# A change to a kernel

A Trainium2 kernel in raw Bass. Each change is traced through the code before it is run; then its result is given, and at the end why.

## The inputs

From the reference program:

~~~python
D_MODEL = 1024
BATCH = 1
SEQ = 1024
DEPTH = 1
DEC_BATCH = 1
DEC_SEQ = 64
PAST_LEN = 2048
CHUNK = 64
D_MIX = D_MODEL
POOL_WIDTH = D_MIX // 2
POOL_WINDOWS = (2, 4, 8, 16)
N_POOL_GROUPS = len(POOL_WINDOWS)
POOL_GROUP_W = POOL_WIDTH // N_POOL_GROUPS
POOL_HIST = max(POOL_WINDOWS) - 1
HEAD_DIM = 64
N_HEADS = (D_MIX - POOL_WIDTH) // HEAD_DIM
N_KV_HEADS = 2
GQ = N_HEADS // N_KV_HEADS
ATTN_WIDTH = N_HEADS * HEAD_DIM
KV_WIDTH = N_KV_HEADS * HEAD_DIM
IN_WIDTH = POOL_WIDTH + ATTN_WIDTH + 2 * KV_WIDTH
WINDOW = 128
PREV_CHUNKS = WINDOW // CHUNK
N_EXPERTS = 64
TOP_K = 6
N_EXPERT_GROUPS = 8
TOPK_GROUPS = 4
D_EXPERT = 256
D_SHARED = 256
ROUTED_SCALE = 2.5
EXPERT_BLOCK = 128
NORM_EPS = 1e-6
kernel_name = 'streaming_pool_swa_sink_moe'
_drawn_inputs = setup_inputs
def setup_inputs(seed: int = 0) -> dict:
    key = jax.random.key(seed)
    ks = jax.random.split(key, 24)
    def nrm(k, shape, scale):
        return jax.random.normal(k, shape, jnp.float32) * scale
    kv_rows = min(WINDOW, PAST_LEN)
    return {
        'x_prompt': nrm(ks[0], (BATCH, SEQ, D_MODEL), 1.0),
        'x_sample': nrm(ks[1], (DEC_BATCH, DEC_SEQ, D_MODEL), 1.0),
        'c_prompt': nrm(ks[2], (BATCH, D_MODEL), 1.0),
        'c_sample': nrm(ks[3], (DEC_BATCH, D_MODEL), 1.0),
        'state_pool': nrm(ks[4], (DEPTH, DEC_BATCH, POOL_HIST, POOL_WIDTH), 1.0),
        'cache_k': nrm(ks[5], (DEPTH, DEC_BATCH, kv_rows, N_KV_HEADS, HEAD_DIM), 1.0),
        'cache_v': nrm(ks[6], (DEPTH, DEC_BATCH, kv_rows, N_KV_HEADS, HEAD_DIM), 1.0),
        'w_ada': nrm(ks[7], (DEPTH, D_MODEL, 6 * D_MODEL), 0.5 * D_MODEL ** -0.5),
        'b_ada': nrm(ks[8], (DEPTH, 6 * D_MODEL), 0.02),
        'norm_gains': 1.0 + nrm(ks[9], (DEPTH, 4, D_MODEL), 0.05),
        'w_in': nrm(ks[10], (DEPTH, D_MODEL, IN_WIDTH), D_MODEL ** -0.5),
        'w_pool': nrm(ks[11], (DEPTH, N_POOL_GROUPS, POOL_GROUP_W, POOL_GROUP_W), POOL_GROUP_W ** -0.5),
        'pool_scale': 1.0 + nrm(ks[12], (DEPTH, POOL_WIDTH), 0.05),
        'attn_sinks': nrm(ks[13], (DEPTH, N_HEADS), 0.5),
        'w_out': nrm(ks[14], (DEPTH, D_MIX, D_MODEL), D_MIX ** -0.5),
        'w_router': nrm(ks[15], (DEPTH, D_MODEL, N_EXPERTS), D_MODEL ** -0.5),
        'router_bias': nrm(ks[16], (DEPTH, N_EXPERTS), 0.01),
        'w_gate': nrm(ks[17], (DEPTH, N_EXPERTS, D_MODEL, D_EXPERT), D_MODEL ** -0.5),
        'w_up': nrm(ks[18], (DEPTH, N_EXPERTS, D_MODEL, D_EXPERT), D_MODEL ** -0.5),
        'w_down': nrm(ks[19], (DEPTH, N_EXPERTS, D_EXPERT, D_MODEL), D_EXPERT ** -0.5),
        'ws_gate': nrm(ks[20], (DEPTH, D_MODEL, D_SHARED), D_MODEL ** -0.5),
        'ws_up': nrm(ks[21], (DEPTH, D_MODEL, D_SHARED), D_MODEL ** -0.5),
        'ws_down': nrm(ks[22], (DEPTH, D_SHARED, D_MODEL), D_SHARED ** -0.5),
    }
def setup_inputs(seed=0):
    import zlib
    import numpy as np
    out = dict(_drawn_inputs(seed))
    spreads = {}
    factors = {'attn_sinks': 8.0}
    for name, (base, spread) in spreads.items():
        noise = np.random.default_rng([zlib.crc32(name.encode()), seed]).standard_normal(out[name].shape)
        drawn = base * np.exp(spread * noise) if base else spread * noise
        out[name] = __import__('jax').numpy.asarray(drawn.astype(out[name].dtype))
    for name, factor in factors.items():
        out[name] = (out[name] * factor).astype(out[name].dtype)
    return out
~~~

## The kernel

This version passes the check below. Parts that the changes do not touch are left out, as marked.

~~~python
from contextlib import ExitStack
# ... lines 2 to 7 stand in the diff
ALU = mybir.AluOpType
ACT = mybir.ActivationFunctionType
AX = mybir.AxisListType
P = 128
D = 1024
KD = D // P
SEQ, DEC = 1024, 64
N = SEQ + DEC
NT = -(-N // P)
ROWS = [min(P, N - P * t) for t in range(NT)]
# ... lines 18 to 21 left out
HIST = max(WINDOWS) - 1
HD = 64
# ... lines 24 to 27 left out
NE, TOPK, EG, TOPG = 64, 6, 8, 4
DE = 256
KF = DE // P
SCALE_R = 2.5
EPS = 1e-6
MAX_TILES = -(-(N * TOPK + NE * P) // P)
GROUPS, GROUP = 7, 8
# ... lines 35 to 40 stand in the diff
US = HIST + SEQ
# ... lines 42 to 47 left out
def build(nc, x_prompt, x_sample, c_prompt, c_sample, state_pool, cache_k, cache_v, w_ada, b_ada,
# ... lines 49 to 51 left out
    with ExitStack() as ctx:
        def sb(name, shape, dt=F32):
            return ctx.enter_context(nc.sbuf_tensor(name, shape, dt))
# ... lines 55 to 65 stand in the diff
        a1 = sb("a1", [P, KD, 2])
        ident = sb("ident", [P, P])
# ... lines 68 to 81 left out
        ss2 = sb("ss2", [P, NT])
        r2 = sb("r2", [P, NT])
# ... lines 84 to 87 left out
        rbias = sb("rbias", [P, NE])
        wtab = sb("wtab", [P, TAB])
# ... lines 90 to 108 stand in the diff
               (at(0, KD * 512), at(WSLOT + KD * INW, KD * 512), at(WSLOT + KD * INW + KD * 512, KD * 512),
                tr_at(0, KD * 512))]
# ... lines 111 to 116 left out
        sF = WSLOT + KD * D
        tmpf = at(sF, D)
        junkf = at(sF + D, D)
# ... lines 120 to 122 left out
        vodd = at(3 * WSLOT + NG * UL, 8 * KV).rearrange("p (t n) -> p t n", n=KV)
        assert NG * UL + 8 * KV <= WSLOT
# ... lines 125 to 130 stand in the diff
            return at(at_g[0] - n, n)
# ... lines 132 to 155 stand in the diff
        stin, ckin, stg = s_buf(PW)[0:HIST, :], s_buf(KV), s_buf(P)[0:100, :]
        at_s[0] = 0
# ... lines 158 to 167 left out
        at_h = [0]
        def h_buf(n):
# ... lines 170 to 182 stand in the diff
        gs, gm, top8, ixf = small_g(EG), small_g(EG), small_g(8), small_g(8)
# ... lines 184 to 187 left out
        ps = ctx.enter_context(nc.psum_tensor("ps", [P, 8, 512], F32))
        def bank(b):
            return ps[:, b, :]
        def pair(b):
            return ps[:, b:b + 2, :].rearrange("p b n -> p (b n)")
# ... lines 193 to 197 left out
        bg_in = sem("bg_in")
# ... lines 199 to 205 stand in the diff
        stg_t = sem("stg_t")
# ... lines 207 to 229 left out
        stored = sem("stored")
# ... lines 231 to 252 left out
        x1_s = sem("x1_s")
        ssx_s = sem("ssx_s")
        msx_s = sem("msx_s")
        sqx_s = sem("sqx_s")
        h2a_s = sem("h2a_s")
        h2_s = sem("h2_s")
        h2_st = [sem(f"h2_st{b}") for b in range(2)]
        h2t_mm = sem("h2t_mm")
        h2t_s = sem("h2t_s")
# ... lines 262 to 267 stand in the diff
        sht_mm = sem("sht_mm")
        sht_s = sem("sht_s")
        shd_mm = sem("shd_mm")
# ... lines 271 to 273 left out
        rank_mm = sem("rank_mm")
# ... lines 275 to 291 stand in the diff
        y_in = [sem(f"y_in{t}") for t in range(NT)]
# ... lines 293 to 296 left out
        fin_s = [sem("fin_even"), sem("fin_odd")]
        def chained(eng, s):
            n = [0]
            def link(ins):
                n[0] += 1
                ins.then_inc(s, 1)
                eng.wait_ge(s, n[0])
            return link
        def rows_of(prompt, sample, t):
            return prompt[0, P * t:P * (t + 1), :] if t < SEQ // P else sample[0, :, :]
        ada_view = w_ada[0].rearrange("(k p) n -> p k n", p=P)
        gate_v = w_gate[0].rearrange("e (p k) n -> e p (k n)", k=KD)
        up_v = w_up[0].rearrange("e (p k) n -> e p (k n)", k=KD)
        down_v = w_down[0].rearrange("e (k p) n -> e p k n", p=P)
# ... lines 311 to 328 left out
        def evac_group(eng, n, kind, c, a, n_):
            src = bank(n % 4)
# ... lines 331 to 342 left out
            if c < 8:
                return copy(q[:, c - 4, a:a + n_], src[:, 0:n_])
# ... lines 345 to 350 stand in the diff
            with eng.Fori(0, GROUPS) as g:
                with eng.If(g * GROUP + NE <= last):
# ... lines 353 to 357 left out
        def _(sp):
# ... lines 359 to 376 left out
            for i, (v, kind, gain_row) in enumerate(VECS):
# ... lines 378 to 382 left out
                for k in range(KD):
# ... lines 384 to 386 left out
                    sp.dma_start(piece[m % PIECES], ada_view[:, k, D * v:D * (v + 1)]).then_inc(piece_in[m % PIECES], 16)
# ... lines 388 to 390 left out
            sp.dma_start(v_p[0, 0].rearrange("s h d -> s (h d)"), vt[:, 7, :]).then_inc(stored, 16)
            sp.dma_start(v_s[0, 0, DEC:WIN].rearrange("s h d -> s (h d)"), vt[0:DEC, 9, :]).then_inc(stored, 16)
            sp.wait_ge(proj_mm, N_PROJ)
            sp.dma_start(wo[:, 0:NG, :], w_out[0, 0:PW].rearrange("(k p) n -> p k n", p=P)).then_inc(w_out_s, 16)
            for h in range(2):
# ... lines 396 to 419 stand in the diff
            sp.wait_ge(h2t_mm, NT)
            sp.wait_ge(h2_st[0], 16 * ((NT + 1) // 2))
            sp.wait_ge(h2_st[1], 16 * (NT // 2))
            sp.wait_ge(h2_s, NT)
            load_expert(0, 1)
# ... lines 425 to 430 stand in the diff
            sp.wait_ge(tables, 1)
            load_expert(0, 2)
            sp.wait_ge(w_slot_s[0], 48)
            sp.sem_inc(w_ready, 1)
            sp.wait_ge(w_slot_s[1], 48)
            sp.sem_inc(w_ready, 1)
            sp.wait_ge(w_slot_s[2], 48)
            sp.sem_inc(w_ready, 1)
            with sp.Fori(1, NE // RING) as g:
                for s in range(RING):
                    last_of = sp.value_load(lasti[0:1, :].rearrange("a (g s) -> a s g", s=RING)[:, s, bass.ds(g - 1, 1)], min_val=0, max_val=MAX_TILES - 1)
                    sp.wait_ge(dn_mm, last_of + 1)
                    load_expert(g, s)
                    if s == 0:
                        sp.wait_ge(w_slot_s[RING - 1], g * 48)
                    else:
                        sp.wait_ge(w_slot_s[s - 1], g * 48 + 48)
# ... lines 448 to 460 stand in the diff
        def _(pool):
# ... lines 462 to 499 left out
            for n, (qc, _, _, _, _) in enumerate(CHUNKS):
                if n >= 2:
                    pool.wait_ge(sc_mm, n - 1)
                for h in range(2):
                    r = slice(64 * h, 64 * h + 64)
                    pool.tensor_copy(qbd[n % 2][r, :, r], q[r, :, qc:qc + CHUNK]).then_inc(qbd_s, 1)
# ... lines 506 to 514 stand in the diff
                    pool.wait_ge(h2t_mm, t - 1)
# ... lines 516 to 527 stand in the diff
            gather_bound, add_bound = pool.to_reg(N - 1), pool.to_reg(N + P - 1)
# ... lines 529 to 534 left out
            def scatter_add(i):
                pool.wait_ge(yw_s, i + 2)
                pool.sem_inc(pool_turn, 1)
# ... lines 538 to 547 stand in the diff
            last = pool.value_load(lasti[0:1, NE - 1:NE], min_val=NE - 1, max_val=MAX_TILES - 1)
# ... lines 549 to 554 stand in the diff
            tiles(pool, tile, last)
            scatter_add(last)
# ... lines 557 to 563 stand in the diff
            act.wait_ge(colv_s, 1)
# ... lines 565 to 567 left out
            for g in range(3):
                three = range(3 * g, 3 * g + 3)
                for t in three:
                    r = slice(0, ROWS[t])
                    act.wait_ge(x_in[t], 16)
# ... lines 573 to 602 left out
            def exps(n):
# ... lines 604 to 608 left out
                for j in range(NJ):
                    src = ps[:, 2 * (n % 2) + j // 2, 192 * (j % 2):192 * (j % 2) + nk]
                    ins = act.activation(probs[b][:, j, 0:nk], src, ACT.Exp, bias=small[:, b, 1, j:j + 1],
                                         scale=HD ** -0.5, accum_out=small[:, b, 4, j:j + 1])
# ... lines 613 to 627 left out
            def h2t_copy(t):
                act.wait_ge(h2t_mm, t + 1)
                act.activation(hT[:, :, P * t:P * t + ROWS[t]],
                               pair(4).rearrange("p (k n) -> p k n", k=KD)[:, :, 0:ROWS[t]], ACT.Copy).then_inc(h2t_s, 1)
            for t in range(NT):
# ... lines 633 to 635 left out
                    act.wait_ge(h2_s, t)
# ... lines 637 to 646 stand in the diff
            act.wait_ge(log_mm, NT)
# ... lines 648 to 653 stand in the diff
                if t >= 1:
                    act.wait_ge(sha_s, t)
                act.activation(sgs[r, :], bank(4)[r, 0:DE], ACT.Silu).then_inc(shs_s, 1)
# ... lines 657 to 695 stand in the diff
# ... lines 696 to 700 left out
        def _(dve):
# ... lines 702 to 823 left out
            for t in range(NT):
# ... lines 825 to 829 left out
                dve.scalar_tensor_tensor(tmpf[r, :], pair(2 * (t % 2))[r, :], r1[r, t:t + 1], rowsb[r, 0, c, :],
                                         ALU.mult, ALU.mult).then_inc(res_s, 1)
                dve.wait_ge(ssx_s, t + 1)
# ... lines 833 to 840 stand in the diff
# ... lines 841 to 848 left out
            half = NT * EG * EG
# ... lines 850 to 902 left out
            ef = score[0:1, 0:4, :].rearrange("p t e -> p (t e)")[:, 0:TAB]
            step = NT * NE * TOPK // NE
            for a in range(0, TAB, step):
                m = min(step, TAB - a)
                past = rtmp[0:1, :].bitcast(BF16)[:, 0:m * NE].rearrange("p (i e) -> p i e", e=NE)
# ... lines 908 to 914 stand in the diff
                e = dve.value_load(etab[0:1, bass.ds(i, 1)], min_val=0, max_val=NE - 1)
                dve.scalar_tensor_tensor(oh, pos[:, bass.ds(e, 1), :].rearrange("p a t -> p t a").to_broadcast([P, NT, P]),
                                         base[:, bass.ds(i, 1)], iota1[:, :].unsqueeze(1).to_broadcast([P, NT, P]),
                                         ALU.subtract, ALU.is_equal).then_inc(oh_s, 1)
            def slots(i):
# ... lines 920 to 922 left out
                dve.tensor_reduce(wtab[:, bass.ds(i, 1)], s[:, 2:5], AX.X, ALU.add).then_inc(dstep, 1)
                dve.wait_ge(dstep, 2 * i + 1)
                dve.tensor_scalar(sl[:, 1:2], sl[:, 0:1], 0.0, padcol[:, 0:1], ALU.is_equal, ALU.mult).then_inc(dstep, 1)
                dve.wait_ge(dstep, 2 * i + 2)
                dve.scalar_tensor_tensor(itab[:, bass.ds(i, 1)], sl[:, 0:1], -1.0, sl[:, 1:2], ALU.add, ALU.add)
                dve.scalar_tensor_tensor(idxg[:, 0:1], sl[:, 0:1], -1.0, sl[:, 1:2], ALU.add, ALU.add).then_inc(idx_s, 1)
# ... lines 929 to 964 stand in the diff
# ... lines 965 to 967 left out
                for t in range(3 * g, 3 * g + 3):
                    r, c = slice(0, ROWS[t]), t // (SEQ // P)
                    dve.scalar_tensor_tensor(y_t(t)[r, :], y_t(t)[r, :], r3[r, t:t + 1], rowsb[r, 3, c, :],
# ... lines 971 to 977 stand in the diff
# ... lines 978 to 1124 left out
            for t in range(NT + 1):
# ... lines 1126 to 1128 left out
                    h2_t(t - 1)
# ... lines 1130 to 1154 stand in the diff
                if t >= 1:
                    pe.wait_ge(shd_mm, t)
                for k in range(KF):
                    ins = pe.transpose(bank(5)[:, P * k:P * k + ROWS[t]], acts[r, P * k:P * (k + 1)], ident[r, r])
                ins.then_inc(sht_mm, 1)
# ... lines 1160 to 1166 stand in the diff
# ... lines 1167 to 1182 left out
            def x_t(i):
                pe.wait_ge(gathered, 16 * (i + 1))
# ... lines 1185 to 1215 stand in the diff
            last = pe.value_load(lasti[0:1, NE - 1:NE], min_val=NE - 1, max_val=MAX_TILES - 1)
            def tile(i):
# ... lines 1218 to 1222 left out
                pe.wait_ge(yw_s, i)
# ... lines 1224 to 1253 left out
~~~

## The check

Each version is built for the chip and then run in the instruction-level simulator with its race detector on. The run must end, and the outputs must be finite and agree with the reference within bounds. A version can fail by a data race, a semaphore race, a deadlock, NaN or inf, wrong values, a read of memory that it has not written, or a refusal by the build. The simulator fills memory that was never written with NaN and refuses most reads of bytes that still belong to an earlier tile. The race detector takes semaphore waits and drains, with what follows from them, as order. Queue order serves between TensorE's matmuls and transposes, except in the row-tile case below; on another engine it does not order a compute instruction's write after an earlier compute instruction's read, whatever the distance. It also counts as data races, when nothing orders them, two engines on one PSUM bank and 32-partition quadrant, reads included; two matmuls from different row tiles of one tiling mode into one bank and quadrant; and two Pool instructions in which different Q7 cores both read or both write the same 16 partitions, the cores being counted from each operand's start partition. A wait on an engine's compute instruction covers its earlier compute instructions. Most reads of SBUF or PSUM bytes last written under another tensor's name are refused, padding included.

## Change 1, to the kernel above

~~~diff
--- before.py
+++ after.py
@@ -2,6 +2,7 @@
 import concourse.bass as bass
 from concourse import mybir
 F32 = mybir.dt.float32
+F32R = mybir.dt.float32r
 BF16 = mybir.dt.bfloat16
 I32 = mybir.dt.int32
 U32 = mybir.dt.uint32
@@ -35,6 +36,8 @@
 assert NE + GROUPS * GROUP >= MAX_TILES
 TAB = NE + GROUPS * GROUP + 2
 RING = 4
+HIS = 2
+SBUF_AT = 16512
 PIECES = 4
 WSLOT = KD * 2 * DE + KF * D
 UL = HIST + SEQ + HIST + DEC
@@ -55,11 +58,23 @@
         def sem(name):
             return ctx.enter_context(nc.semaphore(name))
         h2_rows = nc.dram_tensor("h2_rows", (N, D), F32, kind="Internal").ap()
+        x1_rows = nc.dram_tensor("x1_rows", (N, D), F32, kind="Internal").ap()
         y_acc = nc.dram_tensor("y_acc", (N + P, D), F32, kind="Internal").ap()
-        x = sb("x", [P, NT, D])
-        rowsb = sb("rowsb", [P, 4, 2, D])
-        tr = sb("tr", [P, KD * N])
-        big = sb("big", [P, RING * WSLOT])
+        BIG, TR, XS, RW = RING * WSLOT, KD * N, NT * D, 4 * 2 * D
+        arena = sb("arena", [P, BIG + TR + XS + RW])
+        big = arena[:, 0:BIG]
+        tr = arena[:, BIG:BIG + TR]
+        xs = arena[:, BIG + TR:BIG + TR + XS]
+        rowsb = arena[:, BIG + TR + XS:BIG + TR + XS + RW].rearrange("p (a c n) -> p a c n", a=4, c=2)
+        def f32r_at(name, where, n):
+            return nc.alloc_sbuf_tensor_at(name, [P, n], F32R, offset=SBUF_AT + 4 * where)
+        lor = f32r_at("lo_ring", 0, BIG)
+        hi_gu = f32r_at("hi_gate_up", BIG + TR, (HIS - 1) * WSLOT + 2 * KD * DE)
+        hi_dn = f32r_at("hi_down", BIG + TR + 2 * KD * DE, (HIS - 1) * WSLOT + KF * D)
+        MAT = KD * DE
+        raw = [nc.alloc_sbuf_tensor_at(f"raw{m}", [P, (RING - 1) * WSLOT + MAT], F32, offset=SBUF_AT + 4 * MAT * m)
+               for m in range(3)]
+        assert WSLOT == 3 * MAT
         colv = sb("colv", [P, 100])
         sil = sb("sil", [P, KD, 2])
         mods = sb("mods", [P, 2 * KD, 2])
@@ -90,19 +105,23 @@
         itab = sb("itab", [P, TAB])
         idxg = sb("idxg", [P, 1], I32)
         idxs = sb("idxs", [P, 1], I32)
+        wcol = sb("wcol", [P, 1])
         sl = sb("sl", [P, 4])
         etab = sb("etab", [1, TAB], I32)
+        ftab = sb("ftab", [1, TAB], I32)
         lasti = sb("lasti", [1, NE], I32)
         hT = tr[:, :].rearrange("p (k n) -> p k n", k=KD)
         def tr_at(at, n):
             return tr[:, at:at + n]
         xg = tr_at(0, D)
-        xT = tr_at(D, D).rearrange("p (k n) -> p k n", k=KD)
-        yw = tr_at(2 * D, D)
-        oh = tr_at(3 * D, NT * P // 2).bitcast(BF16).rearrange("p (t s) -> p t s", t=NT)
-        sg = tr_at(4 * D, DE)
-        act_m = tr_at(4 * D + DE, DE)
-        actT_m = tr_at(4 * D + 2 * DE, DE).rearrange("p (k n) -> p k n", k=KF)
+        yw = tr_at(D, D)
+        oh = tr_at(2 * D, NT * P // 2).bitcast(BF16).rearrange("p (t s) -> p t s", t=NT)
+        sg = tr_at(3 * D, DE)
+        act_m = tr_at(3 * D + DE, DE)
+        def f32r_tiles(name, where, k):
+            return f32r_at(name, where, k * P)[:, :].rearrange("p (k n) -> p k n", k=k)
+        xTh, xTl = f32r_tiles("xTh", BIG + 4 * D, KD), f32r_tiles("xTl", BIG + 5 * D, KD)
+        aTh, aTl = f32r_tiles("aTh", BIG + 6 * D, KF), f32r_tiles("aTl", BIG + 6 * D + DE, KF)
         def at(a, n):
             return big[:, a:a + n]
         ada = [a_.rearrange("p (k n) -> p k n", k=KD) for a_ in
@@ -125,6 +144,8 @@
         wpool = at(vat + 10 * KV, NG * P).rearrange("p (g n) -> p g n", g=NG)
         assert vat + 10 * KV + NG * P <= 3 * WSLOT
         at_g = [2 * WSLOT]
+        Xh, Xl = f32r_tiles("Xh", sF + 2 * D, KD), f32r_tiles("Xl", sF + 3 * D, KD)
+        aTsh, aTsl = f32r_tiles("aTsh", BIG + TR + WSLOT, KF), f32r_tiles("aTsl", BIG + TR + WSLOT + DE, KF)
         def g_buf(n):
             at_g[0] += n
             assert at_g[0] <= sF + 2 * D
@@ -132,24 +153,21 @@
         shy = [g_buf(D), g_buf(D)]
         sgs, ups, acts = g_buf(DE), g_buf(DE), g_buf(DE)
         actTs = g_buf(KF * P).rearrange("p (k n) -> p k n", k=KF)
-        def wslot(s):
-            return at(WSLOT * s, WSLOT)
-        wsh = wslot(3)
-        def gate_up(w):
-            return w[:, 0:KD * 2 * DE].rearrange("p (m k n) -> p m k n", m=2, k=KD)
-        def down(w):
-            return w[:, KD * 2 * DE:WSLOT].rearrange("p (k n) -> p k n", k=KF)
+        def x1_t(t):
+            return at(D * t, D)
         def y_t(t):
-            return at(D * t, D)
+            return at(2 * WSLOT + D * t, D)
+        def xf(t):
+            return xs[:, WSLOT + D * (t % 3):WSLOT + D * (t % 3 + 1)]
+        assert WSLOT + 3 * D <= XS
         xb = [rowsb[:, 1 + b // 2, b % 2, :] for b in range(6)]
         rowsb_flat = rowsb[:, :, :, :].rearrange("p a c n -> p (a c n)")
         mrow = rowsb_flat[0:2, 0:2 * D]
-        scr = x[:, :, :].rearrange("p t n -> p (t n)")
         at_s = [0]
         def s_buf(n):
             at_s[0] += n
             assert at_s[0] <= NT * D
-            return scr[:, at_s[0] - n:at_s[0]]
+            return xs[:, at_s[0] - n:at_s[0]]
         piece = [s_buf(D) for _ in range(PIECES)]
         acc = [s_buf(D), s_buf(D)]
         brow, grow = s_buf(D), s_buf(D)
@@ -170,13 +188,14 @@
             at_h[0] += n
             assert at_h[0] <= 3 * 2 * D
             return hb[:, at_h[0] - n:at_h[0]]
+        score = h_buf(NT * NE).rearrange("p (t e) -> p t e", t=NT)
+        rtmp = h_buf(NT * NE * TOPK // 2)
+        g8 = rtmp[:, 2 * NT * NE:3 * NT * NE].rearrange("p (t g n) -> p t g n", t=NT, g=EG)
+        sel = h_buf(NT * NE).rearrange("p (t e) -> p t e", t=NT)
+        at_h[0] = HIS * WSLOT - XS
         wp = h_buf(NT * NE * 5 // 2).bitcast(BF16).rearrange("p (t e c) -> p t e c", t=NT, e=NE)
         pos = h_buf(NT * NE).rearrange("p (e t) -> p e t", t=NT)
-        score = h_buf(NT * NE).rearrange("p (t e) -> p t e", t=NT)
-        rtmp = h_buf(NT * NE * TOPK // 2)
-        sel = h_buf(NT * NE).rearrange("p (t e) -> p t e", t=NT)
         mask = h_buf(NT * NE).rearrange("p (t e) -> p t e", t=NT)
-        g8 = h_buf(NT * EG * 8).rearrange("p (t g n) -> p t g n", t=NT, g=EG)
         def small_g(n, k=NT):
             return g_buf(n * k).rearrange("p (t n) -> p t n", t=k)
         maskb = g_buf(NT * NE // 2).bitcast(BF16).rearrange("p (t e) -> p t e", t=NT)
@@ -199,7 +218,6 @@
         acc_s = sem("acc_s")
         mrow_s = sem("mrow_s")
         mcol_mm = sem("mcol_mm")
-        xr_in = [sem(f"xr_in{t}") for t in range(NT)]
         x_in = [sem(f"x_in{t}") for t in range(NT)]
         w_in_s = [sem(f"w_in_s{b}") for b in range(3)]
         w_out_s = sem("w_out_s")
@@ -262,6 +280,12 @@
         log_mm = sem("log_mm")
         score_s = sem("score_s")
         wsh_s = sem("wsh_s")
+        wsh_hi = sem("wsh_hi")
+        wsh_lo = sem("wsh_lo")
+        xh_s = sem("xh_s")
+        xl_s = sem("xl_s")
+        ath_s = sem("ath_s")
+        x1_st = [sem(f"x1_st{b}") for b in range(3)]
         shg_mm = sem("shg_mm")
         shs_s = sem("shs_s")
         sha_s = sem("sha_s")
@@ -275,17 +299,25 @@
         tables = sem("tables")
         w_slot_s = [sem(f"w_slot{s}") for s in range(RING)]
         w_ready = sem("w_ready")
+        round_gu = sem("round_gu")
+        round_d = sem("round_d")
+        lo_g = sem("lo_g")
+        lo_u = sem("lo_u")
+        lo_d = sem("lo_d")
         oh_s = sem("oh_s")
         slot_mm = sem("slot_mm")
         idx_s = sem("idx_s")
         gathered = sem("gathered")
         xt_mm = sem("xt_mm")
         xt_s = sem("xt_s")
+        xtl_s = sem("xtl_s")
         gu_mm = sem("gu_mm")
         silu_s = sem("silu_s")
         act_s = sem("act_s")
         at_mm = sem("at_mm")
         at_s = sem("at_s")
+        atl_s = sem("atl_s")
+        slot_col = sem("slot_col")
         dn_mm = sem("dn_mm")
         yw_s = sem("yw_s")
         added = sem("added")
@@ -345,6 +377,24 @@
             to = a if a < SEQ else SEQ + WIN
             return copy(kT[:, to:to + n_], src[:, 0:n_])
         NCH = len(CHUNKS)
+        def raw_of(e, m):
+            return raw[m][:, bass.ds((e & (RING - 1)) * WSLOT, MAT)]
+        def lo_of(e, m, n=1):
+            return lor[:, bass.ds((e & (RING - 1)) * WSLOT + m * MAT, n * MAT)]
+        def hi_of(e, m, n=1):
+            if m == 2:
+                return hi_dn[:, bass.ds((e & (HIS - 1)) * WSLOT, MAT)]
+            return hi_gu[:, bass.ds((e & (HIS - 1)) * WSLOT + m * MAT, n * MAT)]
+        def split_rest(eng, e, m):
+            return eng.tensor_tensor(lo_of(e, m), raw_of(e, m), hi_of(e, m).bitcast(F32), ALU.subtract)
+        def raw_at(m, s):
+            return raw[m][:, s * WSLOT:s * WSLOT + MAT]
+        def sh_raw(m):
+            return raw_at(m, 3)
+        def sh_lo(m):
+            return lor[:, 3 * WSLOT + m * MAT:3 * WSLOT + (m + 1) * MAT]
+        def sh_hi(m):
+            return hi_dn[:, 0:MAT] if m == 2 else hi_gu[:, m * MAT:(m + 1) * MAT]
         def tiles(eng, tile, last):
             with eng.Fori(1, NE) as i:
                 tile(i)
@@ -396,24 +446,27 @@
                 src = w_out[0, PW + 256 * h:PW + 256 * (h + 1)].rearrange("(j d) n -> d j n", d=HD)
                 sp.dma_start(wo[64 * h:64 * h + 64, NG:NG + NJ, :], src).then_inc(w_out_s, 16)
             def load_expert(g, s):
-                w = gate_up(wslot(s))
-                def of(v):
-                    return v.rearrange("(g s) p n -> s g p n", s=RING)[s, bass.ds(g, 1)].rearrange("a p n -> (a p) n")
-                sp.dma_start(w[:, 0].rearrange("p k n -> p (k n)"), of(gate_v)).then_inc(w_slot_s[s], 16)
-                sp.dma_start(w[:, 1].rearrange("p k n -> p (k n)"), of(up_v)).then_inc(w_slot_s[s], 16)
-                d = down_v.rearrange("(g s) p k n -> s g p k n", s=RING)[s, bass.ds(g, 1)]
-                sp.dma_start(down(wslot(s)), d.rearrange("a p k n -> (a p) k n"))\
-                  .then_inc(w_slot_s[s], 16)
+                for m, v in enumerate((gate_v, up_v)):
+                    src = v.rearrange("(g s) p n -> s g p n", s=RING)[s, bass.ds(g, 1)].rearrange("a p n -> (a p) n")
+                    sp.dma_start(raw_at(m, s), src).then_inc(w_slot_s[s], 16)
+                src = down_v.rearrange("(g s) p k n -> s g p k n", s=RING)[s, bass.ds(g, 1)].rearrange("a p k n -> (a p) k n")
+                sp.dma_start(raw_at(2, s).rearrange("p (k n) -> p k n", k=KF), src).then_inc(w_slot_s[s], 16)
             sp.wait_ge(pv_mm, NCH)
             sp.wait_ge(outs_st, 64)
-            for t in range(NT):
-                sp.dma_start(x[0:ROWS[t], t, :], rows_of(x_prompt, x_sample, t)).then_inc(xr_in[t], 16)
-            gu = gate_up(wsh)
-            sp.dma_start(gu[:, 0].rearrange("p k n -> p (k n)"), ws_gate[0].rearrange("(p k) n -> p (k n)", k=KD)).then_inc(wsh_s, 16)
-            sp.dma_start(gu[:, 1].rearrange("p k n -> p (k n)"), ws_up[0].rearrange("(p k) n -> p (k n)", k=KD)).then_inc(wsh_s, 16)
-            sp.dma_start(down(wsh), ws_down[0].rearrange("(k p) n -> p k n", p=P)).then_inc(wsh_s, 16)
+            for t in range(3):
+                sp.dma_start(xf(t)[0:ROWS[t], :], rows_of(x_prompt, x_sample, t)).then_inc(x_in[t], 16)
+            sp.dma_start(raw_at(0, 3), ws_gate[0].rearrange("(p k) n -> p (k n)", k=KD)).then_inc(wsh_s, 16)
+            sp.dma_start(raw_at(1, 3), ws_up[0].rearrange("(p k) n -> p (k n)", k=KD)).then_inc(wsh_s, 16)
+            sp.dma_start(raw_at(2, 3).rearrange("p (k n) -> p k n", k=KF), ws_down[0].rearrange("(k p) n -> p k n", p=P)).then_inc(wsh_s, 16)
             load_expert(0, 0)
             for t in range(NT):
+                sp.wait_ge(x1_s, t + 1)
+                sp.dma_start(x1_rows[P * t:P * t + ROWS[t], :], xf(t)[0:ROWS[t], :]).then_inc(x1_st[t % 3], 16)
+                if 1 <= t < NT - 2:
+                    u_ = t + 2
+                    sp.wait_ge(x1_st[u_ % 3], 16 * (u_ // 3))
+                    sp.wait_ge(h2a_s, t)
+                    sp.dma_start(xf(u_)[0:ROWS[u_], :], rows_of(x_prompt, x_sample, u_)).then_inc(x_in[u_], 16)
                 sp.wait_ge(h2_s, t + 1)
                 sp.dma_start(h2_rows[P * t:P * t + ROWS[t], :], h2p[t % 2][0:ROWS[t], :]).then_inc(h2_st[t % 2], 16)
             sp.wait_ge(mix_mm, NT)
@@ -425,6 +478,7 @@
             for t in range(NT):
                 sp.wait_ge(shy_s, t + 1)
                 sp.dma_start(y_acc[P * t:P * t + ROWS[t], :], shy[t % 2][0:ROWS[t], :]).then_inc(shy_st[t % 2], 16)
+            sp.wait_ge(shd_mm, NT)
             load_expert(0, 3)
             for b in range(2):
                 sp.wait_ge(shy_st[b], 16 * ((NT + 1 - b) // 2))
@@ -448,13 +502,19 @@
                     sp.sem_inc(w_ready, 1)
             sp.wait_ge(w_slot_s[RING - 1], 48 * NE // RING)
             sp.sem_inc(w_ready, 1)
+            for t in range(NT):
+                if D * t % WSLOT == 0:
+                    e = NE - RING + D * t // WSLOT
+                    last_of = sp.value_load(lasti[0:1, e:e + 1], min_val=e, max_val=MAX_TILES - 1)
+                    sp.wait_ge(dn_mm, last_of + 1)
+                sp.dma_start(x1_t(t)[0:ROWS[t], :], x1_rows[P * t:P * t + ROWS[t], :]).then_inc(y_in[t], 16)
             last = sp.value_load(lasti[0:1, NE - 1:NE], min_val=NE - 1, max_val=MAX_TILES - 1)
             sp.wait_ge(added, 16 * (last + 2))
             for t in range(NT):
                 sp.dma_start(y_t(t)[0:ROWS[t], :], y_acc[P * t:P * t + ROWS[t], :]).then_inc(y_in[t], 16)
             for t in range(NT):
                 sp.wait_ge(fin_s[t % 2], t // 2 + 1)
-                sp.dma_start(rows_of(y_prompt, y_sample, t), x[0:ROWS[t], t, :]).then_inc(stored, 16)
+                sp.dma_start(rows_of(y_prompt, y_sample, t), x1_t(t)[0:ROWS[t], :]).then_inc(stored, 16)
             sp.wait_ge(stored, 16 * (2 + NT))
             sp.wait_ge(pool_st, 32)
         @block.gpsimd
@@ -506,9 +566,9 @@
                     pool.wait_ge(qbd_s, 2 * n + h + 1)
             for t in range(NT):
                 r, c = slice(0, ROWS[t]), t // (SEQ // P)
-                pool.wait_ge(xr_in[t], 16)
+                pool.wait_ge(x_in[t], 32)
                 pool.wait_ge(res_s, t + 1)
-                pool.tensor_tensor(x[r, t, :], x[r, t, :], tmpf[r, :], ALU.add).then_inc(x1_s, 1)
+                pool.tensor_tensor(xf(t)[r, :], xf(t)[r, :], tmpf[r, :], ALU.add).then_inc(x1_s, 1)
                 pool.wait_ge(h2a_s, t + 1)
                 if t >= 2:
                     pool.wait_ge(h2_st[t % 2], 16 * (t // 2))
@@ -516,12 +576,31 @@
                 pool.tensor_tensor(h2p[t % 2][r, :].rearrange("p (k q) -> p q k", k=KD),
                                    junkf[r, :].rearrange("p (q k) -> p q k", k=KD),
                                    rowsb[r, 2, c, :].rearrange("p (q k) -> p q k", k=KD), ALU.add).then_inc(h2_s, 1)
-            for t in range(NT):
+                if t == 5:
+                    pool.wait_ge(wsh_hi, 2)
+                    pool.tensor_tensor(sh_lo(1), sh_raw(1), sh_hi(1).bitcast(F32), ALU.subtract).then_inc(wsh_lo, 1)
+            def rest(out, of, hi):
+                return pool.tensor_tensor(out, of, hi.bitcast(F32), ALU.subtract)
+            def sh_x(t):
+                r = slice(0, ROWS[t])
+                pool.wait_ge(xh_s, t + 1)
+                rest(Xl[:, :, r], hT[:, :, P * t:P * t + ROWS[t]], Xh[:, :, r]).then_inc(xl_s, 1)
+            def sh_act(t):
+                r = slice(0, ROWS[t])
+                pool.wait_ge(ath_s, t + 1)
+                rest(aTsl[:, :, r], actTs[:, :, r], aTsh[:, :, r]).then_inc(sht_s, 1)
+            sh_x(0)
+            for t in range(NT):
+                r = slice(0, ROWS[t])
+                if t >= 1:
+                    sh_act(t - 1)
                 pool.wait_ge(shs_s, 2 * (t + 1))
                 if t >= 1:
                     pool.wait_ge(sht_mm, t)
-                pool.tensor_tensor(acts[0:ROWS[t], :], sgs[0:ROWS[t], :], ups[0:ROWS[t], :], ALU.mult)\
-                    .then_inc(sha_s, 1)
+                pool.tensor_tensor(acts[r, :], sgs[r, :], ups[r, :], ALU.mult).then_inc(sha_s, 1)
+                if t + 1 < NT:
+                    sh_x(t + 1)
+            sh_act(NT - 1)
             for b in range(2):
                 pool.wait_ge(shy_st[b], 16 * ((NT + 1 - b) // 2))
             pool.wait_ge(added, 16)
@@ -538,10 +617,15 @@
                 pool.indirect_dma_start(out=y_acc, out_offset=bass.IndirectOffsetOnAxis(ap=idxs[:, 0:1], axis=0),
                                         in_=yw, in_offset=None, bounds_check=add_bound,
                                         compute_op=ALU.add).then_inc(added, 16)
+            def up_rest(e):
+                pool.wait_ge(round_gu, 2 * e + 2)
+                split_rest(pool, e, 1).then_inc(lo_u, 1)
             pool.wait_ge(shd_mm, NT)
             pool.memset(xg, 0.0).then_inc(uz_s, 1)
             pool.wait_ge(uz_s, 3)
             gather(0)
+            up_rest(0)
+            up_rest(1)
             pool.wait_ge(xt_mm, 1)
             gather(1)
             pool.wait_ge(tables, 1)
@@ -549,6 +633,10 @@
             pool.wait_ge(xt_mm, 2)
             gather(2)
             def tile(i):
+                f = pool.value_load(ftab[0:1, bass.ds(i, 1)], min_val=0, max_val=2)
+                e = pool.value_load(etab[0:1, bass.ds(i, 1)], min_val=0, max_val=NE - 1)
+                with pool.If(f > 1):
+                    up_rest(e + 1)
                 pool.wait_ge(xt_mm, i + 2)
                 gather(i + 2)
                 scatter_add(i - 1)
@@ -557,7 +645,7 @@
             for t in range(0, NT, 2):
                 r = slice(0, ROWS[t])
                 pool.wait_ge(fin_g, t + 1)
-                pool.tensor_tensor(x[r, t, :], x[r, t, :], y_t(t)[r, :], ALU.add).then_inc(fin_s[0], 1)
+                pool.tensor_tensor(x1_t(t)[r, :], x1_t(t)[r, :], y_t(t)[r, :], ALU.add).then_inc(fin_s[0], 1)
         @block.scalar
         def _(act):
             link = chained(act, achain)
@@ -637,10 +725,13 @@
                 act.activation(junkf[r, :], pair(2 * (t % 2))[r, :], ACT.Square, accum_out=ss1[r, t:t + 1]).then_inc(ssm_s, 1)
                 if t >= 1:
                     h2t_copy(t - 1)
+                if 3 <= t < 6:
+                    act.wait_ge(wsh_s, 48)
+                    act.activation(sh_hi(t - 3), sh_raw(t - 3), ACT.Copy).then_inc(wsh_hi, 1)
                 act.wait_ge(msm_s, t + 1)
                 act.activation(r1[r, t:t + 1], ss1[r, t:t + 1], ACT.Sqrt).then_inc(sqm_s, 1)
                 act.wait_ge(x1_s, t + 1)
-                act.activation(junkf[r, :], x[r, t, :], ACT.Square, accum_out=ss2[r, t:t + 1]).then_inc(ssx_s, 1)
+                act.activation(junkf[r, :], xf(t)[r, :], ACT.Square, accum_out=ss2[r, t:t + 1]).then_inc(ssx_s, 1)
                 act.wait_ge(msx_s, t + 1)
                 act.activation(r2[r, t:t + 1], ss2[r, t:t + 1], ACT.Sqrt).then_inc(sqx_s, 1)
             h2t_copy(NT - 1)
@@ -648,6 +739,12 @@
             act.wait_ge(misc_ev, 3)
             act.activation(score[:, 0:8, :], bank(6).rearrange("p (t e) -> p t e", e=NE), ACT.Sigmoid)
             act.activation(score[0:DEC, 8, :], bank(7)[0:DEC, 0:NE], ACT.Sigmoid).then_inc(score_s, 1)
+            def round_x(t):
+                r = slice(0, ROWS[t])
+                if t >= 1:
+                    act.wait_ge(shg_mm, t)
+                    act.wait_ge(xl_s, t)
+                act.activation(Xh[:, :, r], hT[:, :, P * t:P * t + ROWS[t]], ACT.Copy).then_inc(xh_s, 1)
             def sh_silu(t):
                 r = slice(0, ROWS[t])
                 act.wait_ge(shg_mm, t + 1)
@@ -657,39 +754,79 @@
                 act.activation(ups[r, :], bank(4)[r, DE:2 * DE], ACT.Copy).then_inc(shs_s, 1)
             def sh_tail(t):
                 r = slice(0, ROWS[t])
-                act.wait_ge(sht_mm, t + 1)
-                act.activation(actTs[:, :, r], bank(5)[:, 0:DE].rearrange("p (k n) -> p k n", k=KF)[:, :, r], ACT.Copy)\
-                    .then_inc(sht_s, 1)
                 act.wait_ge(shd_mm, t + 1)
                 if t >= 2:
                     act.wait_ge(shy_st[t % 2], 16 * (t // 2))
                 act.activation(shy[t % 2][r, :], pair(0)[r, :], ACT.Copy).then_inc(shy_s, 1)
-            for t in range(NT):
+            def at_copy(t):
+                r = slice(0, ROWS[t])
+                act.wait_ge(sht_mm, t + 1)
+                src = bank(5)[:, 0:DE].rearrange("p (k n) -> p k n", k=KF)[:, :, r]
+                act.activation(actTs[:, :, r], src, ACT.Copy)
+                act.activation(aTsh[:, :, r], src, ACT.Copy).then_inc(ath_s, 1)
+            act.wait_ge(h2_st[0], 16 * ((NT + 1) // 2))
+            act.wait_ge(h2_st[1], 16 * (NT // 2))
+            for b in range(3):
+                act.wait_ge(x1_st[b], 16 * 3)
+            round_x(0)
+            for t in range(NT):
+                if t >= 1:
+                    at_copy(t - 1)
                 sh_silu(t)
+                if t + 1 < NT:
+                    round_x(t + 1)
                 if t >= 1:
                     sh_tail(t - 1)
+            at_copy(NT - 1)
             sh_tail(NT - 1)
+            def round_gate_up(e):
+                act.wait_ge(w_ready, e + 1)
+                for m in range(2):
+                    act.activation(hi_of(e, m), raw_of(e, m), ACT.Copy).then_inc(round_gu, 1)
+            def round_down(e):
+                act.activation(hi_of(e, 2), raw_of(e, 2), ACT.Copy).then_inc(round_d, 1)
             def xt_copy(i):
                 act.wait_ge(xt_mm, i + 1)
-                act.activation(xT, pair(0).rearrange("p (k n) -> p k n", k=KD), ACT.Copy).then_inc(xt_s, 1)
+                act.activation(xTh, pair(0).rearrange("p (k n) -> p k n", k=KD), ACT.Copy).then_inc(xt_s, 1)
             def silu_of(i):
                 act.wait_ge(gu_mm, i + 1)
                 act.activation(sg, bank(4)[:, 0:DE], ACT.Silu).then_inc(silu_s, 1)
+            def at_copy(i):
+                act.wait_ge(at_mm, i + 1)
+                act.activation(aTh, bank(5)[:, 0:DE].rearrange("p (k n) -> p k n", k=KF), ACT.Copy).then_inc(at_s, 1)
+            def y_of(i):
+                act.wait_ge(slot_col, i + 1)
+                act.wait_ge(dn_mm, i + 1)
+                act.activation(yw, pair(2), ACT.Copy, scale=wcol[:, 0:1]).then_inc(yw_s, 1)
+            act.wait_ge(tables, 1)
+            act.wait_ge(shd_mm, NT)
+            round_gate_up(0)
             xt_copy(0)
+            round_gate_up(1)
+            round_down(0)
             silu_of(0)
             xt_copy(1)
-            act.wait_ge(tables, 1)
             last = act.value_load(lasti[0:1, NE - 1:NE], min_val=NE - 1, max_val=MAX_TILES - 1)
             def tile(i):
+                f = act.value_load(ftab[0:1, bass.ds(i, 1)], min_val=0, max_val=2)
+                e = act.value_load(etab[0:1, bass.ds(i, 1)], min_val=0, max_val=NE - 1)
+                at_copy(i - 1)
+                with act.If(f > 1):
+                    round_gate_up(e + 1)
+                with act.If(f > 0):
+                    round_down(e)
                 act.wait_ge(gu_mm, i + 1)
                 act.wait_ge(act_s, i)
                 act.activation(sg, bank(4)[:, 0:DE], ACT.Silu).then_inc(silu_s, 1)
                 xt_copy(i + 1)
+                y_of(i - 1)
             tiles(act, tile, last)
+            at_copy(last)
+            y_of(last)
             for g in range(3):
                 for t in range(3 * g, 3 * g + 3):
                     r = slice(0, ROWS[t])
-                    act.wait_ge(y_in[t], 16)
+                    act.wait_ge(y_in[t], 32)
                     ins = act.activation(pair(4)[r, :], y_t(t)[r, :], ACT.Square, accum_out=ss3[r, t:t + 1])
                     if t < 3 * g + 2:
                         link(ins)
@@ -833,8 +970,12 @@
                 mean_eps(ss2[r, t:t + 1]).then_inc(msx_s, 1)
                 dve.wait_ge(sqx_s, t + 1)
                 link(dve.reciprocal(r2[r, t:t + 1], r2[r, t:t + 1]))
-                dve.scalar_tensor_tensor(junkf[r, :], x[r, t, :], r2[r, t:t + 1], rowsb[r, 1, c, :],
+                dve.scalar_tensor_tensor(junkf[r, :], xf(t)[r, :], r2[r, t:t + 1], rowsb[r, 1, c, :],
                                          ALU.mult, ALU.mult).then_inc(h2a_s, 1)
+                if t in (4, 6):
+                    m = t - 4
+                    dve.wait_ge(wsh_hi, m + 1)
+                    dve.tensor_tensor(sh_lo(m), sh_raw(m), sh_hi(m).bitcast(F32), ALU.subtract).then_inc(wsh_lo, 1)
             dve.wait_ge(h2_s, NT)
             dve.wait_ge(log_mm, NT)
             dve.memset(score[:, 8, :], 0.0).then_inc(misc_ev, 2)
@@ -908,7 +1049,13 @@
                 link(dve.tensor_tensor(past, cnt[0:1, :].unsqueeze(1).to_broadcast([1, m, NE]),
                                        base[0:1, a:a + m].unsqueeze(2).to_broadcast([1, m, NE]), ALU.is_le))
                 link(dve.tensor_reduce(ef[:, a:a + m], past, AX.X, ALU.add))
-            dve.tensor_scalar(etab[:, :], ef, float(NE - 1), None, ALU.min).then_inc(tables, 1)
+            link(dve.tensor_scalar(ef, ef, float(NE - 1), None, ALU.min))
+            first = rtmp[0:1, 0:TAB]
+            link(dve.memset(first[:, 0:1], 1.0))
+            link(dve.tensor_tensor(first[:, 1:TAB], ef[:, 1:TAB], ef[:, 0:TAB - 1], ALU.is_gt))
+            link(dve.tensor_scalar(rtmp[0:1, TAB:2 * TAB], ef, float(NE - 1), 1.0, ALU.is_lt, ALU.add))
+            dve.tensor_tensor(ftab[:, :], first, rtmp[0:1, TAB:2 * TAB], ALU.mult)
+            dve.tensor_copy(etab[:, :], ef).then_inc(tables, 1)
             dve.wait_ge(tables, 1)
             dve.wait_ge(shd_mm, NT)
             def one_hot(i):
@@ -929,36 +1076,58 @@
             def act_of(i):
                 dve.wait_ge(silu_s, i + 1)
                 dve.tensor_tensor(act_m, sg, bank(4)[:, DE:2 * DE], ALU.mult).then_inc(act_s, 1)
-            def at_copy(i):
-                dve.wait_ge(at_mm, i + 1)
-                dve.tensor_copy(actT_m, bank(5)[:, 0:DE].rearrange("p (k n) -> p k n", k=KF)).then_inc(at_s, 1)
-            def y_of(i):
-                dve.wait_ge(dn_mm, i + 1)
-                dve.tensor_copy(idxs[:, 0:1], itab[:, bass.ds(i, 1)])
-                dve.tensor_scalar(yw, pair(2), wtab[:, bass.ds(i, 1)], None, ALU.mult).then_inc(yw_s, 1)
+            def gate_rest(e):
+                dve.wait_ge(round_gu, 2 * e + 1)
+                split_rest(dve, e, 0).then_inc(lo_g, 1)
+            def down_rest(e):
+                dve.wait_ge(round_d, e + 1)
+                split_rest(dve, e, 2).then_inc(lo_d, 1)
+            def xt_rest(i):
+                dve.wait_ge(xt_s, i + 1)
+                dve.tensor_tensor(xTl, pair(0).rearrange("p (k n) -> p k n", k=KD), xTh.bitcast(F32), ALU.subtract)\
+                    .then_inc(xtl_s, 1)
+            def at_rest(i):
+                dve.wait_ge(at_s, i + 1)
+                dve.tensor_tensor(aTl, bank(5)[:, 0:DE].rearrange("p (k n) -> p k n", k=KF), aTh.bitcast(F32), ALU.subtract)\
+                    .then_inc(atl_s, 1)
+            def slot_columns(i):
+                dve.tensor_copy(wcol[:, 0:1], wtab[:, bass.ds(i, 1)])
+                dve.tensor_copy(idxs[:, 0:1], itab[:, bass.ds(i, 1)]).then_inc(slot_col, 1)
             dve.sem_inc(yw_s, 1)
             one_hot(0)
             slots(0)
+            gate_rest(0)
+            xt_rest(0)
             one_hot(1)
             dve.wait_ge(gathered, 16)
             slots(1)
+            gate_rest(1)
+            down_rest(0)
             one_hot(2)
             act_of(0)
+            xt_rest(1)
             dve.wait_ge(gathered, 32)
             slots(2)
             last = dve.value_load(lasti[0:1, NE - 1:NE], min_val=NE - 1, max_val=MAX_TILES - 1)
             def tile(i):
-                at_copy(i - 1)
+                f = dve.value_load(ftab[0:1, bass.ds(i, 1)], min_val=0, max_val=2)
+                e = dve.value_load(etab[0:1, bass.ds(i, 1)], min_val=0, max_val=NE - 1)
+                at_rest(i - 1)
                 one_hot(i + 2)
+                with dve.If(f > 1):
+                    gate_rest(e + 1)
                 act_of(i)
+                xt_rest(i + 1)
                 dve.wait_ge(gathered, 16 * (i + 2))
                 slots(i + 2)
                 dve.wait_ge(added, 16 * i)
-                y_of(i - 1)
+                slot_columns(i - 1)
+                with dve.If(f > 0):
+                    down_rest(e)
             tiles(dve, tile, last)
-            at_copy(last)
+            at_rest(last)
             dve.wait_ge(added, 16 * (last + 1))
-            y_of(last)
+            slot_columns(last)
             for g in range(3):
                 three = slice(3 * g, 3 * g + 3)
                 dve.wait_ge(fin_ss, g + 1)
@@ -971,7 +1140,7 @@
                                              ALU.mult, ALU.mult).then_inc(fin_g, 1)
                     if t % 2:
                         dve.wait_ge(fin_g, t + 1)
-                        dve.tensor_tensor(x[r, t, :], x[r, t, :], y_t(t)[r, :], ALU.add).then_inc(fin_s[t % 2], 1)
+                        dve.tensor_tensor(x1_t(t)[r, :], x1_t(t)[r, :], y_t(t)[r, :], ALU.add).then_inc(fin_s[t % 2], 1)
         @block.tensor
         def _(pe):
             pe.wait_ge(const_pool, 1)
@@ -1130,25 +1299,29 @@
                 if t >= 2:
                     logits(t - 2)
             logits(NT - 1)
-            def swiglu_in(xt, w, cols):
-                gu = gate_up(w)
+            def passes(out, at_h, at_l, w_h, w_l, k, first, last):
+                pe.matmul(out, at_h[:, k, :], w_h, start=first, stop=False)
+                pe.matmul(out, at_h[:, k, :], w_l, start=False, stop=False)
+                return pe.matmul(out, at_l[:, k, :], w_h, start=False, stop=last)
+            def swiglu_in(xh, xl, wh, wl):
+                gh, gl = [w.rearrange("p (m k n) -> p m k n", m=2, k=KD) for w in (wh, wl)]
                 for k in range(KD):
-                    ins = pe.matmul(bank(4)[0:cols, :], xt[:, k, :], gu[:, :, k, :], start=(k == 0), stop=(k == KD - 1))
+                    ins = passes(bank(4), xh, xl, gh[:, :, k, :], gl[:, :, k, :], k, k == 0, k == KD - 1)
                 return ins
-            def swiglu_out(b, at_, w, cols):
-                d = down(w)
+            def swiglu_out(b, ah, al, wh, wl):
                 for half in range(2):
+                    c = slice(512 * half, 512 * half + 512)
+                    dh, dl = [w.rearrange("p (k n) -> p k n", k=KF) for w in (wh, wl)]
                     for k in range(KF):
-                        ins = pe.matmul(bank(b + half)[0:cols, :], at_[:, k, 0:cols], d[:, k, 512 * half:512 * half + 512],
-                                        start=(k == 0), stop=(k == KF - 1))
+                        ins = passes(bank(b + half), ah, al, dh[:, k, c], dl[:, k, c], k, k == 0, k == KF - 1)
                 return ins
-            pe.wait_ge(wsh_s, 48)
+            pe.wait_ge(wsh_lo, 3)
+            at_lo = 3 * WSLOT
             def sh_out(t):
-                r = slice(0, ROWS[t])
                 pe.wait_ge(sht_s, t + 1)
                 if t >= 1:
                     pe.wait_ge(shy_s, t)
-                swiglu_out(0, actTs, wsh, ROWS[t]).then_inc(shd_mm, 1)
+                swiglu_out(0, aTsh, aTsl, hi_dn[:, 0:MAT], lor[:, at_lo + 2 * MAT:at_lo + 3 * MAT]).then_inc(shd_mm, 1)
             def sh_t(t):
                 r = slice(0, ROWS[t])
                 pe.wait_ge(sha_s, t + 1)
@@ -1160,7 +1333,8 @@
             for t in range(NT):
                 if t >= 1:
                     sh_t(t - 1)
-                swiglu_in(hT[:, :, P * t:P * t + ROWS[t]], wsh, ROWS[t]).then_inc(shg_mm, 1)
+                pe.wait_ge(xl_s, t + 1)
+                swiglu_in(Xh, Xl, hi_gu[:, 0:2 * MAT], lor[:, at_lo:at_lo + 2 * MAT]).then_inc(shg_mm, 1)
                 if t >= 1:
                     sh_out(t - 1)
                 if t == 6:
@@ -1185,31 +1359,31 @@
                 for k in range(KD):
                     ins = pe.transpose(pair(0)[:, P * k:P * (k + 1)], xg[:, P * k:P * (k + 1)], ident[:, :])
                 ins.then_inc(xt_mm, 1)
-            def ring_slot(i):
-                e = pe.value_load(etab[0:1, bass.ds(i, 1)], min_val=0, max_val=NE - 1)
-                return e, (e & (RING - 1)) * WSLOT
+            def expert(i):
+                return pe.value_load(etab[0:1, bass.ds(i, 1)], min_val=0, max_val=NE - 1)
             def expert_in(i):
-                e, o = ring_slot(i)
-                pe.wait_ge(w_ready, e + 1)
-                pe.wait_ge(xt_s, i + 1)
-                swiglu_in(xT, big[:, bass.ds(o, WSLOT)], P).then_inc(gu_mm, 1)
+                e = expert(i)
+                pe.wait_ge(lo_g, e + 1)
+                pe.wait_ge(lo_u, e + 1)
+                pe.wait_ge(xtl_s, i + 1)
+                swiglu_in(xTh, xTl, hi_of(e, 0, 2), lo_of(e, 0, 2)).then_inc(gu_mm, 1)
             def act_t(i):
                 pe.wait_ge(act_s, i + 1)
                 for k in range(KF):
                     ins = pe.transpose(bank(5)[:, P * k:P * (k + 1)], act_m[:, P * k:P * (k + 1)], ident[:, :])
                 ins.then_inc(at_mm, 1)
             def expert_out(i):
-                e, o = ring_slot(i)
-                pe.wait_ge(at_s, i + 1)
-                swiglu_out(2, actT_m, big[:, bass.ds(o, WSLOT)], P).then_inc(dn_mm, 1)
+                e = expert(i)
+                pe.wait_ge(lo_d, e + 1)
+                pe.wait_ge(atl_s, i + 1)
+                swiglu_out(2, aTh, aTl, hi_of(e, 2), lo_of(e, 2)).then_inc(dn_mm, 1)
             pe.wait_ge(tables, 1)
             pe.wait_ge(shy_s, NT)
             slots(0)
+            x_t(0)
             pe.wait_ge(idx_s, 1)
             slots(1)
-            x_t(0)
             expert_in(0)
-            pe.wait_ge(xt_s, 1)
             x_t(1)
             pe.wait_ge(idx_s, 2)
             slots(2)
~~~

### Trace

1. Hunks in order.
   - F32R, `HIS=2`, `SBUF_AT=16512`.
   - x, rowsb, tr and big become one `arena`; `lor`, `hi_gu`, `hi_dn` and `raw[0..2]` are laid over it.
   - New `wcol`, `ftab`; the tr tiles are repacked with f32r `xTh/xTl/aTh/aTl`; shared `Xh/Xl/aTsh/aTsl`.
   - `x1_t`, moved `y_t`, three-buffer `xf`; h_buf order changes, with `g8` inside `rtmp`.
   - New semaphores; `xr_in` goes and `x_in` is reused to 32.
   - SP streams x and stores `x1_rows`. Pool, ACT and DVE split weights and activations. `y_of` moves to ACT. PE does three passes per product.

2. Geometry, in words. WSLOT=6144, MAT=2048, BIG=24576, TR=8704, XS=9216, RW=8192; the sum 50688 equals the four old tensors, so growth is only `wcol` and `ftab`. `raw[2]` ends at 4096+20480=24576=BIG. Relative to xs, `hi_gu` covers 0..10240 and `hi_dn` 4096..12288, interleaved per slot: gate/up 0..4096 and 6144..10240, down 4096..6144 and 10240..12288. These are disjoint. The tail reaches rowsb word 3072, and `at_h[0] = HIS * WSLOT - XS` is 3072. `arena` is the first `sb` call. Its true address against 16512 cannot be formed from the printed lines. The start of `hb` is unprinted too; its limit 3*2*D suggests rows 0..2, leaving row 3 for the end.

3. Does the x stream overwrite a live buffer? At t=1, u_=3 replaces tile 0: `x1_st[0]`≥16 and `h2a_s`≥1 cover the store and DVE's read; ACT's Square precedes through `ssx_s`. At t=6, u_=8 replaces tile 5: `x1_st[2]`≥32, `h2a_s`≥6. Pool needs `x_in[t]`≥32, the total of both loads. SP at t waits for `x1_s` t+1, which depends only on loads already issued. No cycle, no overwrite.

4. Shared weights. ACT rounds m=0,1,2 at t=3,4,5 into xs 0..6144, clear of `xf` at 6144..9216. `wsh_s`≥48 follows SP's `pv_mm` and `outs_st` waits, so old scratch is dead. DVE takes m=0 at t=4 and m=2 at t=6, Pool m=1 at t=5, each with `wsh_hi`≥m+1. The in-place `lor` write has exactly the `raw` addresses. PE waits `wsh_lo`≥3, the sum of all three, so the mixed incrementers leave no ambiguity.

5. Shared loop, t=0 and 1. `Xh` may cover h2p; ACT first waits both `h2_st` totals, and all `x1_st` for `aTsh` over xf. `round_x(0)`→`xh_s` 1→Pool `xl_s` 1→PE `shg_mm` 1→silu, `shs_s` 2→`sha_s` 1→`sh_t(0)`→`sht_mm` 1→`at_copy`, `ath_s` 1→Pool `sht_s` 1→`sh_out(0)`. `round_x(1)` asks `shg_mm`≥1 and `xl_s`≥1, both met. Can `at_copy(1)` overwrite `aTsh` under `sh_out(0)`? `sh_t(1)` waits `shd_mm`≥1 before its `sht_mm` 2, so no. At t=8 only 64 columns of `Xh` and `aTsh` are renewed while matmuls read 128; the rest was written at t=7 under the same name, and the extra output rows are not read.

6. Reuse after sharing. ACT, Pool, DVE and SP each wait `shd_mm` NT before overwriting hT, slot 3 or the shared hi. Slot 2, covering `Xh`, `Xl` and g_buf, loads after that and after `tables`. `round_gate_up(1)` and `round_down(1)` overwrite score and rtmp; ACT waited for `tables`, whose last increment is on the `etab` copy, which also covers the earlier `ftab` write. `g8` inside rtmp rests on the left-out lines 850 to 902; no conflict is printed.

7. `ftab`: first is 1 where ef grows, the factor 2 where e<63. The links order the in-place clamp, the memset and the compare. So f=2 on first tiles of experts below 63, f=1 on the first of 63, 0 elsewhere. Gate/up of e+1 and down of e are prepared once each, the prologue doing 0, 1 and down 0. `hi_of` reaches at most 6144+4096=10240, its size.

8. Does the hi ring of two overrun? At the first tile i of e, ACT's `at_copy(i-1)` waits `at_mm` i, after PE's gate/up of i-1, so slot e+1 (last used by e-1) is free. For down, ACT's previous `y_of(i-2)` waited `dn_mm` i-1, finishing expert e-2. DVE and Pool readers finish before PE through `lo_g`, `lo_u`, `lo_d`. The trip i=1 has no earlier routed user.

9. Deadlock on weights: SP signals expert E after dn of the last tile of E-3. ACT wants e+1 at the first tile of e, hence dn of e-2, at most tile i-2, already complete. Expert 3 needs only expert 0. The final slot is signalled after the loop, before SP waits for tile results, so x1 reloads do not block it.

10. Prologue: PE `x_t(0)` now precedes `slots(1)`; Pool gathers 0 after `idx_s` 1. ACT rounds 0, copies xT, DVE `xt_rest(0)` gives `xtl_s` 1, and `expert_in(0)` runs. `x_t(1)` then overwrites pair 0; the removed `xt_s` wait is subsumed by `xtl_s`, which also covers ACT. DVE's `act_of(0)` needs silu, hence `gu_mm` 1, with `lo_g` and `lo_u` already available.

11. PSUM pairs: ACT then DVE on pair 0 through `xt_s`, on bank 5 through `at_s`, on bank 4 through `silu_s`. `expert_out` waits `atl_s`, so `aTh` and bank 5 are released before a later transpose. Each instruction has one PSUM input, and Pool none. PE's loop body is partly left out.

12. `y_of` on ACT: `slot_col` i comes after DVE's `added`≥16*i, so scatter i-2 has read `yw` and `idxs`, and `y_of(i-2)` has read `wcol`. `yw_s` has DVE's `sem_inc` and ACT's increments; ACT's first follows `slot_col`, which DVE issues long after `sem_inc`. Ordered, not a semaphore race. Pool's scatter inherits `idxs` through ACT's `yw_s`.

13. End: x1 tiles 0..5 go to slot 0 after expert 60, 6..8 to slot 1 after 61. `y_t` occupies 12288..21504 after all scatters. ACT waits `y_in`≥32, both DMAs; later users follow `fin_ss` and `fin_g`. The `x1_rows` stores were awaited by ACT before sharing, which reaches SP through `shd_mm`. All these reads carry the arena name.

14. F32R: stationary and moving operands are both F32R, with moving 2×256=512 columns into one bank. Every producer writes the F32R name. The lo×lo term alone is dropped, so values should agree closely. Whether the builder accepts an F32R output from a Pool `tensor_tensor` is not stated by the Trainium skill; that, with the fixed base address, is the remaining doubt.

15. Weighing: no printed fault was found. The riskiest new access is the rounding into the two-deep hi ring, closed by `act.wait_ge(at_mm, i + 1)` in `at_copy(i-1)` and `act.wait_ge(dn_mm, i + 1)` in `y_of`. The forecast is a pass, with a build refusal or a race in unprinted lines as the lesser chances.

Verdict before the run: it passes the check (chance of passing: 74 in 100).

### Result

The version passed the check.

## Why change 1 passed

A near version read memory that it had not written, or went out of bounds:

~~~text
RuntimeError: Attempt to read data for sbuf tensor raw0_52 (id: 10) accessed memory that's potentially conflicting with
  - arena (line 57, 
~~~

From that version to this one (the hunks that bear on the fault; 5 others are left out):

~~~diff
--- before.py
+++ after.py
@@ -154,11 +154,4 @@
         sgs, ups, acts = g_buf(DE), g_buf(DE), g_buf(DE)
         actTs = g_buf(KF * P).rearrange("p (k n) -> p k n", k=KF)
-        def wslot(s):
-            return at(WSLOT * s, WSLOT)
-        wsh = wslot(3)
-        def gate_up(w):
-            return w[:, 0:KD * 2 * DE].rearrange("p (m k n) -> p m k n", m=2, k=KD)
-        def down(w):
-            return w[:, KD * 2 * DE:WSLOT].rearrange("p (k n) -> p k n", k=KF)
         def x1_t(t):
             return at(D * t, D)
@@ -395,6 +388,8 @@
         def split_rest(eng, e, m):
             return eng.tensor_tensor(lo_of(e, m), raw_of(e, m), hi_of(e, m).bitcast(F32), ALU.subtract)
+        def raw_at(m, s):
+            return raw[m][:, s * WSLOT:s * WSLOT + MAT]
         def sh_raw(m):
-            return raw[m][:, 3 * WSLOT:3 * WSLOT + MAT]
+            return raw_at(m, 3)
         def sh_lo(m):
             return lor[:, 3 * WSLOT + m * MAT:3 * WSLOT + (m + 1) * MAT]
@@ -452,20 +447,16 @@
                 sp.dma_start(wo[64 * h:64 * h + 64, NG:NG + NJ, :], src).then_inc(w_out_s, 16)
             def load_expert(g, s):
-                w = gate_up(wslot(s))
-                def of(v):
-                    return v.rearrange("(g s) p n -> s g p n", s=RING)[s, bass.ds(g, 1)].rearrange("a p n -> (a p) n")
-                sp.dma_start(w[:, 0].rearrange("p k n -> p (k n)"), of(gate_v)).then_inc(w_slot_s[s], 16)
-                sp.dma_start(w[:, 1].rearrange("p k n -> p (k n)"), of(up_v)).then_inc(w_slot_s[s], 16)
-                d = down_v.rearrange("(g s) p k n -> s g p k n", s=RING)[s, bass.ds(g, 1)]
-                sp.dma_start(down(wslot(s)), d.rearrange("a p k n -> (a p) k n"))\
-                  .then_inc(w_slot_s[s], 16)
+                for m, v in enumerate((gate_v, up_v)):
+                    src = v.rearrange("(g s) p n -> s g p n", s=RING)[s, bass.ds(g, 1)].rearrange("a p n -> (a p) n")
+                    sp.dma_start(raw_at(m, s), src).then_inc(w_slot_s[s], 16)
+                src = down_v.rearrange("(g s) p k n -> s g p k n", s=RING)[s, bass.ds(g, 1)].rearrange("a p k n -> (a p) k n")
+                sp.dma_start(raw_at(2, s).rearrange("p (k n) -> p k n", k=KF), src).then_inc(w_slot_s[s], 16)
             sp.wait_ge(pv_mm, NCH)
             sp.wait_ge(outs_st, 64)
             for t in range(3):
                 sp.dma_start(xf(t)[0:ROWS[t], :], rows_of(x_prompt, x_sample, t)).then_inc(x_in[t], 16)
-            gu = gate_up(wsh)
-            sp.dma_start(gu[:, 0].rearrange("p k n -> p (k n)"), ws_gate[0].rearrange("(p k) n -> p (k n)", k=KD)).then_inc(wsh_s, 16)
-            sp.dma_start(gu[:, 1].rearrange("p k n -> p (k n)"), ws_up[0].rearrange("(p k) n -> p (k n)", k=KD)).then_inc(wsh_s, 16)
-            sp.dma_start(down(wsh), ws_down[0].rearrange("(k p) n -> p k n", p=P)).then_inc(wsh_s, 16)
+            sp.dma_start(raw_at(0, 3), ws_gate[0].rearrange("(p k) n -> p (k n)", k=KD)).then_inc(wsh_s, 16)
+            sp.dma_start(raw_at(1, 3), ws_up[0].rearrange("(p k) n -> p (k n)", k=KD)).then_inc(wsh_s, 16)
+            sp.dma_start(raw_at(2, 3).rearrange("p (k n) -> p k n", k=KF), ws_down[0].rearrange("(k p) n -> p k n", p=P)).then_inc(wsh_s, 16)
             load_expert(0, 0)
             for t in range(NT):
~~~

The likeliest break was the aliasing of `raw`, `lor` and the hi tensors over `arena`. By the check's stated rule, most reads of bytes last written under another tensor's name are refused, even at the right address.

In the near version, `load_expert` and the shared load wrote through `gate_up(wslot(s))`, `down(wslot(s))` and `wsh`. Those resolve through `at` to `big`, a slice of `arena`. ACT then read the same bytes through `raw_of` or `sh_raw`. The message names exactly that pair, `raw0_52` reading against `arena`. The first such read is likely the shared rounding, `act.activation(sh_hi(t - 3), sh_raw(t - 3), ACT.Copy)`.

Here the loads write `raw_at(m, s)`, for instance `sp.dma_start(raw_at(0, 3), ...)`, so ACT, Pool and DVE read under the writer's name. The `lor` rests then overwrite in place and PE reads `lor`. The final `x1_t` and `y_t` tiles are both loaded and read through `arena`.

Five other hunks between the two versions are not printed, so what they change is not judged here.

On a chip. No chip run of this version is shown, and a pass in the simulator leaves that open.

The trace in hindsight. The forecast was right, but no step asked under which name the expert and shared loads write what `raw` reads. Step 4 matched addresses only ("exactly the raw addresses"), step 13 covered the final arena tiles and step 14 the F32R producers. The name is closed by `raw_at` in the loads.

Step 8, "The trip i=1 has no earlier routed user", holds for the down half alone: if tile 1 begins expert 1, `round_gate_up(2)` reuses slot 0, which tile 0 used; `at_copy(0)`, waiting `at_mm` 1, protects it.

Steps 5 and 10 rightly traced the shared loop and the prologue through without a cycle. Step 2 guessed the start of `hb`, step 6 rested on left-out routing lines, step 11 on PE's loop. The result settles the simulator's acceptance of the base address and of Pool's F32R output.

To carry over. When a change lays differently named tensors over one SBUF region, check for every read that the last writer of those bytes, DMA loads included, used the same tensor name; equal addresses and semaphore order do not satisfy this checker.
